# A change to a kernel

A Trainium2 kernel in raw Bass. Each change is traced through the code before it is run; then its result is given, and at the end why.

## The inputs

From the reference program:

~~~python
D_MODEL = 1024
BATCH = 1
SEQ = 1024
DEPTH = 1
N_Q_HEADS = 8
N_KV_HEADS = 2
HEAD_DIM = 64
Q_GROUP = N_Q_HEADS // N_KV_HEADS
ATTN_WIDTH = N_Q_HEADS * HEAD_DIM
KV_WIDTH = N_KV_HEADS * HEAD_DIM
WINDOW = 128
BLOCK = 128
N_BUCKETS = 32
MAX_DISTANCE = 128
NEG_INF = -1e30
SSM_WIDTH = D_MODEL // 2
SSM_GROUP = 16
SSM_GROUPS = SSM_WIDTH // SSM_GROUP
SSM_STATE = 64
DT_MIN = 1e-3
DT_MAX = 1e-1
N_BRANCHES = 2
D_FF = 4 * D_MODEL
IN_WIDTH = ATTN_WIDTH + 2 * KV_WIDTH + SSM_WIDTH + N_BRANCHES * D_MODEL
SPLITS = (ATTN_WIDTH, ATTN_WIDTH + KV_WIDTH, ATTN_WIDTH + 2 * KV_WIDTH,
          ATTN_WIDTH + 2 * KV_WIDTH + SSM_WIDTH, ATTN_WIDTH + 2 * KV_WIDTH + SSM_WIDTH + D_MODEL)
RMS_EPS = 1e-6
CHUNK = 128
A_GROUPS = 8
A_WIDTH = 512
A_HEAD = A_WIDTH // A_GROUPS
B_WIDTH = 512
CONV_WIDTH = 3
C_WIDTH = 512
POOL_WINDOWS = (2, 4, 8, 16)
C_GROUP = C_WIDTH // len(POOL_WINDOWS)
IN_TOTAL = 3 * A_WIDTH + 4 * B_WIDTH + 2 * C_WIDTH + 3 * D_MODEL
LN_EPS = 1e-5
def setup_inputs(seed=0):
    out = dict(first_inputs(seed))
    for name, value in second_inputs(seed + 1).items():
        if name != "x":
            out[name + "_2"] = value
    return out
def setup_inputs(seed=0):
    import zlib
    import numpy as np
    out = dict(_drawn_inputs(seed))
    spreads = {}
    factors = {'sinks': 6.553, 'lam_re': 8.0}
    for name, (base, spread) in spreads.items():
        noise = np.random.default_rng([zlib.crc32(name.encode()), seed]).standard_normal(out[name].shape)
        drawn = base * np.exp(spread * noise) if base else spread * noise
        out[name] = __import__('jax').numpy.asarray(drawn.astype(out[name].dtype))
    for name, factor in factors.items():
        out[name] = (out[name] * factor).astype(out[name].dtype)
    return out
~~~

## The kernel

This version passes the check below. Parts that the changes do not touch are left out, as marked.

~~~python
import concourse.bass as bass
from concourse import mybir
from contextlib import ExitStack
import numpy as np
P = 128
SEQ, D = 1024, 1024
KD = D // P
MT = SEQ // P
HALF = SEQ // 2
HEADS, KV, HD = 8, 2, 64
BUCKETS, WINDOW, MAXD = 32, 128, 128
G, C, NS = 32, 16, 64
# ... lines 13 to 21 left out
RMS_EPS, LN_EPS = 1e-6, 1e-5
NEG = -1e30
ROWLEN = 3 * P
A_U, A_V, A_Z, B_X, B_B, B_C, B_Z, C_X, C_Z, G_A, G_B, G_C = [0, 512, 1024, 1536, 2048, 2560, 3072, 3584, 4096,
                                                              4608, 5632, 6656]
UNITS16 = [(n, g) for n in range(MT) for g in range(KV)]
PANELS = []
def pair(name, n, dmas=1):
    for i in range(0, n, 2):
        PANELS.append(([(name, i), (name, i + 1)], dmas))
def single(name, n):
    for i in range(n):
        PANELS.append(([(name, i)], 1))
pair("q", 4, 2)
pair("kv", 2)
pair("u", 4)
pair("g", 32)
pair("at", 8, 2)
pair("gl", 4)
# ... lines 41 to 52 stand in the diff
pair("fi", 4)
seven_panels(RUNS[0])
for _i in range(LAST_HIDDEN, 4 * FCH, 2):
    PANELS.append(([("fi", _i), ("fi", _i + 1)], 1))
pair("au", 4)
single("v2w", 2)
pair("az", 4)
seven_panels(RUNS[1])
PANELS.append(([("plw", 0)], 0))
pair("cx", 4)
pair("cz", 4)
MERGE_ORDER = "cab"
for _n in MERGE_ORDER:
    pair(_n + "p", 8)
PANELS.append(([("w3", i) for i in range(4)], 0))
WHOLE = ("wo", "v2w", "w3", "plw", "P")
DEPTH_K = {"at": KW, "gl": KW, "sb": KW, "ap": KW, "bp": KW, "cp": KW}
UNIT, PANEL_OF, LAST_OF, LOADED, RING, RING_KEYS = {}, {}, [], [], {}, []
_sum, SLOT, _slots = [0, 0], [], []
# ... lines 72 to 83 left out
for _i in range(2):
    _order.remove(("wo", _i))
    _order.insert(_order.index(("sb", 5 + _i)) + 1, ("wo", _i))
for _i in range(4):
    _order.remove(("w3", _i))
    _order.insert(_order.index(("bp", min(5 + _i, 7))) + 1 + (_i == 3), ("w3", _i))
_order.remove(("plw", 0))
_order.insert(_order.index(("cx", 1)) + 1, ("plw", 0))
# ... lines 92 to 116 left out
def seven_fills(run, banks):
    return [(("P", p, j), banks[p % 2]["abc".index("acabaca"[j])]) for p in run[0] for j in range(7)]
FILLS += [(("fi", t), "A%d" % (t % 2)) for t in range(4)]
FILLS += seven_fills(RUNS[0], (("A0a", "A0b", "X1a"), ("X0a", "X0b", "X1b")))
FILLS += [(("fi", t), "A%d" % (t % 2)) for t in range(LAST_HIDDEN, 4 * FCH)]
# ... lines 122 to 147 left out
for _n, _load in enumerate(LOADS):
    if _n < 4:
        _slot, PLACE[_load] = _n, None
    elif _load[0] == 3 and _load[2] == (0, 0):
# ... lines 152 to 172 left out
TAIL += [("az", 0), ("az", 1), ("sg", 0), ("az", 2), ("sg", 1), ("az", 3), ("sg", 2), ("sg", 3)]
FILLS += [(key, ("X0", "X1", "A0", "A1")[i % 4]) for i, key in enumerate(TAIL)]
FILLS += seven_fills(RUNS[1], (("X1a", "X1b", "A0a"), ("A1a", "A1b", "X0a")))
POOLED = [("cx", t) for t in range(4)] + [("cz", 0), ("cz", 1), ("pl", 0), ("cz", 2), ("pl", 1), ("cz", 3), ("pl", 2), ("pl", 3)]
# ... lines 177 to 182 left out
FIRST_HOME = {n: 2 * (RING[n, 2] % 2) for r, n, k in RUNS}
# ... lines 184 to 207 left out
def hybrid_kernel(nc, io, out):
# ... lines 209 to 212 left out
    with ctx:
# ... lines 214 to 332 left out
        def psum(key):
# ... lines 334 to 336 left out
            h = "ab".index(b[2])
# ... lines 338 to 345 left out
        w_hi, w_lo, tile_done = sem("w_hi"), sem("w_lo"), sem("tile_done")
# ... lines 347 to 376 left out
        a_sum, w_sum, step_done = sem("hidden_sum"), sem("out_weights_sum"), sem("out_step")
# ... lines 378 to 393 left out
        fg_in, xr3_in = rows1_in, xr1_in
        W3_IN = (id_in, pre1_in, wo_in, pl_in)
        block = ctx.enter_context(nc.Block())
        def filled(eng, key):
            eng.wait_ge(tile_done, DONE[key])
        def freed(eng, key):
            eng.wait_ge(evicted[BUF[key]], TURN[key] + 1)
        def perm(t):
            return t.rearrange("p (h t) -> p t h", t=TAU)
        def unperm(t):
            return t.rearrange("p (t h) -> p t h", t=TAU)
        def in_time(t):
            return t.rearrange("p (h t) -> p h t", t=TAU)
        def by_time(t):
            return t.rearrange("p (t h) -> p h t", t=TAU)
        def unit_of(t, key, i):
            if key[0] == "q":
                return t.rearrange("p k (a j d) -> p k a j d", a=2, j=2)[:, :, :, i, :]
            return t[:, :, i * P:(i + 1) * P]
        def unit_home(t, key):
            return t.rearrange("p k (a d) -> p k a d", a=2) if key[0] == "q" else t
        def seven_home(t, p, j):
            q = (7 * p + j + FIRST_HOME[run_of(p)[1]]) % 4
            return t[:, q // 2, KW * (q % 2):KW * (q % 2) + KW, :]
        def seven_weights(p, j):
            quarter = raw[:, SLOT[PANEL_OF["P", p, 0][0]]]
            return (quarter[:, 0:KW, 0:P], S1[:], S2[:], quarter[:, KW:KD, 0:P], S3[:], S4[:],
                    quarter[:, KW:KD, P:2 * P])[j]
        STORED1 = (48, 48, 32)
# ... lines 423 to 429 stand in the diff
                eng.wait_ge(a_sum, 4 * (u // 2) + (4 if u % 2 else 3))
        slot_in = [(merge_in[i], 64 if i < 3 else 32) for i in range(5)] + [(u_in[i], 16) for i in range(2)] + [(g_out[0], 256)]
        sums_out, kept_in = [(m_out[i], 64) for i in range(2)], y_out
        def landed(eng, load):
            if load[0] == 3 and load[2] == (0, 0):
                eng.wait_ge(kept_in[load[1] % 2], 16 * 2 * TAU + 16 * (load[1] // 2 + 1))
                return
            i, n = LANDED_AT[load]
            eng.wait_ge(slot_in[i][0], slot_in[i][1] + 16 * n)
        def sums_stored(eng, q):
            eng.wait_ge(sums_out[q % 2][0], sums_out[q % 2][1] + 16 * (q // 2 + 1))
        def load_home(load):
            j, c, what = load
            if PLACE[load] is not None:
                return ring[PLACE[load]][:]
            if j == 3:
                return kept[c][:]
            return (H2R if what == "hidden" else W2R)[:, j]
        def out_weights(s):
# ... lines 449 to 467 left out
        def _(sp):
# ... lines 469 to 632 left out
            def fi_panel(t):
                panel(("fi", t), wf1[:, :, P * t:P * (t + 2)])
            fi_panel(0)
            for m in range(2, MT):
# ... lines 637 to 642 left out
                if m == 3:
                    fi_panel(2)
            def seven_panel(p, w, col):
                panel(("P", p, 0), w[:, :, col:col + 256])
            def h_store(T):
                S, i = stage[T % 3], T // 2
                sp.wait_ge(hs_ready, T + 1)
                if T % 2:
                    sp.dma_start(a_scr[5:7, i].rearrange("a p c -> p a c"), S[:].rearrange("p (a c) -> p a c", a=2)
                                 ).then_inc(x1_out[T % 3], 16)
                else:
                    sp.dma_start(a_scr[0, i], S[:, HALF:SEQ]).then_inc(x1_out[T % 3], 16)
            def sum_store(q):
                sp.wait_ge(a_sum, 4 * q + 4)
                sp.dma_start(a_scr[1:5, q].rearrange("a p c -> p a c"), SB[q % 2][:]).then_inc(sums_out[q % 2][0], 16)
# ... lines 658 to 671 left out
                else:
                    src = wf2[what[0]][:, 4 * c:4 * c + 4, W4 * what[1]:W4 * (what[1] + 1)]
                sp.dma_start(load_home(load), src).then_inc(slot_in[i][0], 16)
            def out_loads(*steps):
                for load in LOADS:
                    if load[:2] in steps and not (load[0] == 3 and load[2] == (0, 0)):
                        out_load(load)
            def kept_load(c):
                if c >= 2:
                    sp.wait_ge(kept_in[c % 2], 16 * 2 * TAU + 16 * (c // 2))
                sp.dma_start(kept[c][:], wf2[0][:, 4 * c:4 * c + 4, 0:W4]).then_inc(kept_in[c % 2], 16)
            def x1_in(m):
                sp.dma_start(xr2[m][:], x1_scr[m * P:(m + 1) * P, :]).then_inc(x_in[m], 16)
            for p in RUNS[0][0]:
                seven_panel(p, wf1, 2 * P * (p + 2))
                h_store(2 * p)
                h_store(2 * p + 1)
                if p:
                    sum_store(p - 1)
# ... lines 691 to 712 stand in the diff
            sp.wait_ge(w_lo, UNIT["fi", 4 * FCH - 1] + 1)
            sp.dma_start(post2[:], bass.AP(io["norm_mlp_post"].tensor, 0, [[0, P], [1, D]])).then_inc(rows2_in, 16)
            sp.dma_start(pre3[:], bass.AP(io["norm_g_2"].tensor, 0, [[0, P], [1, D]])).then_inc(rows2_in, 16)
            for c in range(CHUNKS):
                out_loads((2, c))
                kept_load(c)
                out_loads((3, c))
            for c in range(CHUNKS):
                out_loads((4, c))
            def sums_past(c):
                sp.wait_ge(w_sum, SUM_NO[STEP[4, c]])
            out_loads((5, 0))
            sums_past(3)
            for m in range(4):
                x1_in(m)
            panel(("au", 0), w2[:, :, A_U:A_U + 256])
            x1_in(4)
            x1_in(5)
            out_loads(*((5, c) for c in (1, 2, 3)), *((6, c) for c in range(CHUNKS)))
# ... lines 732 to 749 left out
            sp.dma_start(cnt[:], bass.AP(io["window_scale"].tensor, 0, [[0, P], [1, KW * 16]]).rearrange(
                "p (t w) -> p t w", t=KW)).then_inc(block2_in, 16)
            panel(("v2w", 1), w2[:, :, A_V + 256:A_V + 512])
            def pair_panels(name, col):
                for i in range(2):
                    panel((name, 2 * i), w2[:, :, col + 256 * i:col + 256 * (i + 1)])
            def second_panel(p):
                kind, i, n = SEVEN[p]
                seven_panel(p, w2, (G_A, G_B, G_C)[i] + 256 * n if kind == "g" else (B_X, B_C, B_B, B_Z)[n] + 256 * i)
            def gate_store(p):
                kind, i, n = SEVEN[p]
                sp.wait_ge(stage_done, 3 * p + 3)
                freed(sp, ("P", p, 6))
                for h in range(2):
                    row, t = D * i + 256 * n + P * h, stage_of(p, h)
                    sp.dma_start(g2_scr[row:row + P, :], stage[t % 3][:]).then_inc(x1_out[t % 3], 16)
            def b_store(i):
                for h in range(2):
                    sp.wait_ge(b_product, 2 * i + h + 1)
# ... lines 769 to 784 stand in the diff
                row = D * "abc".index(s) + P * f
                sp.dma_start(dst, g2_scr[row:row + P, :]).then_inc(signal, 16)
            sp.wait_ge(w_lo, UNIT[last] + 1)
            assert state[0] == PANEL_AT["plw", 0]
            state[0] += 1
            sp.dma_start(PLR[:], io["w_pool_2"].rearrange("o g c d -> c (o g) d")).then_inc(pl_in, 16)
            pair_panels("cx", C_X)
            b_store(1)
            for i in range(3):
                staged(sp, i, (19, 19, 18)[i])
            filled(sp, last)
            for f in range(KW):
                gate_load("c", f, M[:, f, :], gate_in2)
            panel(("cz", 0), w2[:, :, C_Z:C_Z + 256])
            for f in range(KW, KD):
                gate_load("c", f, M[:, f, :], gate_in2)
            panel(("cz", 2), w2[:, :, C_Z + 256:C_Z + 512])
            def merge_panel(s, i):
                wp = io["w_p%s_2" % s].rearrange("o (k p) n -> p (o k) n", p=P)
# ... lines 804 to 864 left out
        def _(act):
# ... lines 866 to 871 left out
                if n == "plw":
                    return PLH[:]
                if n == "v2w":
                    return V2WH[:, :, 256 * i:256 * (i + 1)]
                return W3H[:, :, 256 * i:256 * (i + 1)]
            def hi(key):
                assert UNIT[key] == state[0], key
                state[0] += 1
                p, i = PANEL_OF[key]
                if p in HOME:
                    if key[0] == "w3":
                        act.wait_ge(W3_IN[key[1]], 32)
                    else:
                        act.wait_ge(*{("wo", 0): (wo_in, 16), ("wo", 1): (sink_in, 32), ("plw", 0): (pl_in, 16)}[key])
                else:
                    act.wait_ge(w_in_s[SLOT[p]], LOADED[p])
                if key in RING:
                    r, kb = RING[key], DEPTH_K.get(key[0], KD)
                    if r >= 2:
                        filled(act, RING_KEYS[r - 2])
                    for run, name, follow_keys in RUNS:
                        if key in follow_keys:
                            filled(act, ("P", run[-1], 4 + 2 * follow_keys.index(key)))
                    A(unit_home(WH[:, r % 2, 0:kb, :], key), unit_of(raw[:, SLOT[p], 0:kb, :], key, i),
                      ACT.Copy).then_inc(w_hi, 1)
                else:
                    src = raw[:, SLOT[p]]
                    if p in HOME:
                        src = WOR[:, :, 256 * i:256 * (i + 1)] if key[0] == "wo" else PLR[:] if key[0] == "plw" else W3R[:, :, 256 * i:256 * (i + 1)]
                    A(whole_home(key), src, ACT.Copy).then_inc(w_hi, 1)
            def follow(key):
                r = RING[key] + 1
                if r < len(RING_KEYS) and UNIT[RING_KEYS[r]] == state[0]:
                    hi(RING_KEYS[r])
            def seven_hi(p, j):
                key = ("P", p, j)
                assert UNIT[key] == state[0], key
                state[0] += 1
                run, name = run_of(p)[:2]
                q = 7 * (p - run[0]) + j
                if j in (0, 3, 6):
                    act.wait_ge(w_in_s[SLOT[PANEL_OF[key][0]]], LOADED[PANEL_OF[key][0]])
                else:
                    act.wait_ge(s_made, 4 * p + {1: 1, 2: 2, 4: 3, 5: 4}[j])
                filled(act, (name, 2 + q // 2) if q < 4 else ("P", run[0] + (q - 4) // 7, (q - 4) % 7))
                A(seven_home(WH, p, j), seven_weights(p, j), ACT.Copy).then_inc(w_hi, 1)
# ... lines 918 to 1122 left out
            for m in range(MT):
# ... lines 1124 to 1127 left out
                if m == 3:
                    hi(("fi", 0))
                if m == 4:
                    hi(("fi", 1))
            t1_high(6)
            t1_high(7)
            def sum_high(run, n):
                act.wait_ge(t_raw, (1, 2, 2, 3)[n] if run == 0 else 3 + (1, 2, 4, 4)[n])
                A(TH[n][:], TR[n][:], ACT.Copy).then_inc(t_high, 1)
            def seven_act(p, j):
                kind, i, n = SEVEN[p]
                key = ("P", p, j)
                if j in (0, 1, 2):
                    filled(act, key)
                    if p != run_of(p)[0][0]:
                        freed(act, ("P", p - 1, 3 + j))
                    A((c1, c5, c2)[j][:], psum(key), ACT.Copy).then_inc(evicted[BUF[key]], 1)
                if j == 6 and (kind != "b" or n in (0, 3)):
# ... lines 1146 to 1151 left out
                    elif n == 0:
# ... lines 1153 to 1156 left out
                    A(dst[:, 0:HALF], psum(key), func).then_inc(evicted[BUF[key]], 1)
            def seven_func(p, j):
                kind, i, n = SEVEN[p]
                if kind == "b" and n != 3:
                    return
                h = int(j == 4)
                dst = stage[stage_of(p, h) % 3][:] if kind != "b" else Y[:, 2 * (1 - i) + h, :]
                dst = dst[:, 0:HALF] if j == 3 else dst[:, HALF:SEQ]
                freed(act, ("P", p, j))
                A(dst, dst, {"f": ACT.Relu, "g": ACT.Sigmoid, "b": ACT.Silu}[kind]
                  ).then_inc(b_silu if kind == "b" else stage_done, 1)
            def seven_run(r, last_sum):
                run, name, follow_keys = RUNS[r]
                for p in run:
                    for j in range(7):
                        seven_act(p, j)
                        if last_sum and p == run[0] and j == 0:
                            last_sum()
                            sum_high(r, 3)
                        q = 7 * p + j + 4
                        if q < 7 * run.stop:
                            seven_hi(q // 7, q % 7)
                        elif j in (4, 6):
                            hi(follow_keys[j // 2 - 2])
                        if j >= 4:
                            seven_func(p, j - 1)
            def hidden_stage(T):
                filled(act, ("fi", T))
                if T == 0:
                    freed(act, ("t1", 7))
                    for i in range(3):
                        act.wait_ge(x1_out[i], STORED1[i])
                staged(act, T % 3, T // 3)
                summed_past(act, T)
                A(stage[T % 3][:], psum(("fi", T)), ACT.Relu).then_inc(evicted[BUF["fi", T]], 1)
            hi(("fi", 2))
            hidden_stage(0)
            sum_high(0, 0)
            hi(("fi", 3))
            sum_high(0, 1)
            sum_high(0, 2)
            hidden_stage(1)
            seven_hi(0, 0)
            seven_hi(0, 1)
            sum_high(0, 3)
            hidden_stage(2)
            seven_hi(0, 2)
            hidden_stage(3)
            seven_hi(0, 3)
            seven_run(0, None)
            def split_high(s):
                j, c = STEPS[s]
# ... lines 1209 to 1215 stand in the diff
                    step_past(act, s - 2)
                landed(act, (j, c, "hidden"))
                A(high, out_hidden(s), ACT.Copy).then_inc(out_hi, 1)
                if last:
                    act.wait_ge(out_lo, 2 * s)
                if j in SUMMED:
                    act.wait_ge(w_sum, SUM_NO[s])
                else:
                    landed(act, (j, c, WEIGHT_OF[j]))
                A(w_high, out_weights(s), ACT.Copy).then_inc(out_hi, 1)
            def product_copies(j, row, n):
                for m in range(4):
                    filled(act, ("S", j, m))
                    if j == 0 and m == 0:
                        for i in range(3):
                            staged(act, i, (11, 11, 10)[i])
                        for q in (14, 15):
                            sums_stored(act, q)
                    A(F[:, row + m, W4 * n:W4 * (n + 1)], psum(("S", j, m)), ACT.Copy).then_inc(evicted[BUF["S", j, m]], 1)
            def f_square(m):
                for n in range(2):
                    freed(act, ("S", (4, 2, 6, 5)[2 * (m // 4) + n], m % 4))
                    if m == 0 and n == 0:
                        act.wait_ge(sqB, MT)
                    mean_square(2 * m + n, F[:, m, W4 * n:W4 * (n + 1)], junk_c[:], (ssC0, ssC1)[n][:, m:m + 1], sqC)
            def x2_square(m):
                act.wait_ge(x2_made, m + 1)
                act.dma_start(x2_scr[m * P:(m + 1) * P, :], xr2[m][:]).then_inc(x2_out[m], 16)
# ... lines 1244 to 1257 stand in the diff
                    product_copies(0, 4, 0)
                if s == STEP[2, 0]:
                    product_copies(1, 4, 1)
                if s == STEP[4, 0]:
                    product_copies(3, 0, 0)
                r = s - STEP[5, 0] - 1
                if 0 <= r - 1 < 4:
                    x2_square(r - 1)
                if -1 <= r < 3:
                    f_square(r + 1)
                if 0 <= r - 3 < 3:
                    t2_high(r - 3)
                if r == 5:
                    act.wait_ge(xn2, 4)
                    for m in range(4):
                        act.wait_ge(x2_out[m], 16)
                    hi(("au", 0))
                    hi(("au", 1))
            t2_high(3)
# ... lines 1277 to 1298 left out
            hi(("az", 0))
            gelu_u(2)
            filled(act, ("ws", 0))
            A(wst[:], psum(("ws", 0)).rearrange("p (g t) -> p g t", g=8), ACT.Copy).then_inc(evicted[BUF["ws", 0]], 1)
            sum_high(1, 0)
            hi(("az", 1))
            gelu_u(3)
            for m in range(MT):
                filled(act, ("v2", m))
                A(V2[:, m, :], psum(("v2", m))[:, 0:W4], ACT.Gelu_apprx_tanh).then_inc(evicted[BUF["v2", m]], 1)
                if m == 4:
                    sum_high(1, 1)
            for t in range(4):
                filled(act, ("az", t))
                if t:
                    act.wait_ge(a_product, t)
                if t == 0:
                    filled(act, ("v2", MT - 1))
                A(Ga[:], psum(("az", t)), ACT.Silu).then_inc(evicted[BUF["az", t]], 1)
# ... lines 1318 to 1325 stand in the diff
            for i in range(3):
                staged(act, i, (19, 19, 18)[i])
            act.wait_ge(vec_out, 128)
            for key in POOLED:
                if key[0] != "pl":
                    hi(RING_KEYS[RING[key] + 2])
                j = key[1]
                if key[0] != "pl":
                    filled(act, key)
                if key[0] == "cx":
                    A(Y[:, j, :], psum(key), ACT.Copy).then_inc(evicted[BUF[key]], 1)
                    act.wait_ge(c_pooled, j + 1)
                    A(BH[:, j, :], Gm[:, 2 + j % 2, :], ACT.Copy).then_inc(branch_hi, 1)
                elif key[0] == "cz":
                    A(Y[:, j, :], psum(key), ACT.Silu).then_inc(evicted[BUF[key]], 1)
                else:
                    freed(act, key)
                    A(BH[:, j, :], Gm[:, j, :], ACT.Copy).then_inc(branch_hi, 1)
            def high_m(f):
# ... lines 1345 to 1374 left out
        def _(dve):
# ... lines 1376 to 1392 left out
            def lo(key):
                assert UNIT[key] == state[0], key
                state[0] += 1
                p, i = PANEL_OF[key]
                dve.wait_ge(w_hi, UNIT[key] + 1)
                if key in RING:
                    r, kb = RING[key] % 2, DEPTH_K.get(key[0], KD)
                    TT(unit_home(WL[:, r, 0:kb, :], key), unit_of(raw[:, SLOT[p], 0:kb, :], key, i),
                       unit_home(WH[:, r, 0:kb, :], key).bitcast(f32), ALU.subtract).then_inc(w_lo, 1)
                else:
                    high, low = whole_home(key)
                    src = raw[:, SLOT[p]]
                    if p in HOME:
                        src = WOR[:, :, 256 * i:256 * (i + 1)] if key[0] == "wo" else PLR[:] if key[0] == "plw" else W3R[:, :, 256 * i:256 * (i + 1)]
                    TT(low, src, high.bitcast(f32), ALU.subtract).then_inc(w_lo, 1)
            def seven_lo(p, j):
                key = ("P", p, j)
                assert UNIT[key] == state[0], key
                state[0] += 1
                dve.wait_ge(w_hi, UNIT[key] + 1)
                TT(seven_home(WL, p, j), seven_weights(p, j), seven_home(WH, p, j).bitcast(f32), ALU.subtract).then_inc(w_lo, 1)
            def seven_sums(p, ns):
                panel = PANEL_OF["P", p, 0][0]
                quarter = raw[:, SLOT[panel]]
                w11, w12 = quarter[:, 0:KW, 0:P], quarter[:, KW:KD, 0:P]
                w21, w22 = quarter[:, 0:KW, P:2 * P], quarter[:, KW:KD, P:2 * P]
                if ns[0] == 0:
                    dve.wait_ge(w_in_s[SLOT[panel]], LOADED[panel])
                for n in ns:
                    if n == 1 or n == 3:
                        dve.wait_ge(s_made, 4 * p + (1 if n == 1 else 3))
                    dst, left, right, op = ((S1, w21, w22, ALU.add), (S2, S1[:], w11, ALU.subtract), (S3, w11, w21, ALU.subtract),
                                            (S4, w12, S2[:], ALU.subtract))[n]
                    TT(dst[:], left, right, op).then_inc(s_made, 1)
# ... lines 1427 to 1641 left out
            for m in range(MT):
# ... lines 1643 to 1654 left out
                if m == 3:
                    lo(("fi", 0))
                if m == 4:
                    lo(("fi", 1))
# ... lines 1659 to 1671 left out
            def seven_dve(p, j):
                kind, i, n = SEVEN[p]
# ... lines 1674 to 1707 left out
            def b_gate(p, h):
                i = SEVEN[p][1]
# ... lines 1710 to 1716 left out
            def hidden_square(T):
                if T < 4 or T >= LAST_HIDDEN:
                    freed(dve, ("fi", T))
                else:
                    p, h = (T - 4) // 2, T % 2
                    dve.wait_ge(stage_done, 3 * p + 3)
                    if h:
                        freed(dve, ("P", p, 6))
                S = stage[T % 3][:]
                TT(S, S, S, ALU.mult).then_inc(hs_ready, 1)
            def hidden_sum(q, n):
                E, O, S = stage[2 * q % 3], stage[(2 * q + 1) % 3], SB[q % 2]
                first, second = slice(0, HALF), slice(HALF, SEQ)
                if n == 0:
                    dve.wait_ge(hs_ready, 2 * q + 1)
                    if q >= 2:
                        sums_stored(dve, q - 2)
                if n == 1:
                    dve.wait_ge(hs_ready, 2 * q + 2)
                if n >= 2:
                    dve.wait_ge(a_sum, 4 * q + n)
                dst, left, right, op = ((2, E[:, second], E[:, first], ALU.subtract), (0, E[:, first], O[:, first], ALU.add),
                                        (1, S[:, 0], E[:, second], ALU.subtract), (3, O[:, second], S[:, 1], ALU.subtract))[n]
                TT(S[:, dst], left, right, op).then_inc(a_sum, 1)
            def seven_run(r):
                run, name, follow_keys = RUNS[r]
                for p in run:
                    kind, i, n = SEVEN[p]
                    for j in range(7):
                        if j in (3, 4, 5) or j == 6 and kind == "b" and n in (1, 2):
                            seven_dve(p, j)
                        q = 7 * p + j + 4
                        if q < 7 * run.stop:
                            seven_lo(q // 7, q % 7)
                        elif j in (4, 6):
                            lo(follow_keys[j // 2 - 2])
                        if r == 1 and p == run[0] and j == 1:
                            token_sum(3, 3)
                        if kind == "f" and j < 2 and p > run[0]:
                            hidden_square(stage_of(p - 1, j))
                        if kind == "f" and j in (1, 2, 3, 6):
                            hidden_sum(p + 1, (1, 2, 3, 6).index(j))
                        if p + 1 < run.stop and kind == "f" and 2 <= j < 6:
                            seven_sums(p + 1, (j - 2,))
                        if p + 1 < run.stop and kind != "f" and j in (2, 3):
                            seven_sums(p + 1, ((0, 1), (2, 3))[j - 2])
                        if kind == "b" and n == 1 and j == 6:
                            after(last[0])
                            last[0] = convolve(2 * i, 1)
                        if kind == "b" and n == 2 and j == 0:
                            freed(dve, ("P", p - 1, 6))
                            last[1] = convolve(2 * i + 1, 2)
                            after(last[0])
                            convolve(2 * i, 0)
                        if kind == "b" and n == 2 and j == 1:
                            after(last[1])
                            last[1] = convolve(2 * i + 1, 1)
                            after(last[1])
# ... lines 1775 to 1789 left out
            lo(("fi", 2))
            link(TT(TD[2][:], quarter(XBH, 1, 1), quarter(XBL, 1, 1), ALU.add))
            TT(TR[2][:], TD[2][:], TD[0][:], ALU.subtract).then_inc(t_raw, 1)
            hidden_square(0)
            dve.wait_ge(t_raw, 1)
            TT(TR[1][:], TR[2][:], TD[1][:], ALU.add).then_inc(t_raw, 1)
            lo(("fi", 3))
# ... lines 1797 to 1801 left out
            hidden_square(1)
            dve.wait_ge(t_raw, 3)
            seven_sums(0, (0, 1))
            seven_lo(0, 0)
            seven_lo(0, 1)
            sum_low(1, 2)
            for n in range(4):
                hidden_sum(0, n)
            seven_lo(0, 2)
            seven_sums(0, (2, 3))
            sum_low(2, 3)
            seven_lo(0, 3)
            sum_low(3, 4)
            hidden_square(2)
            hidden_square(3)
            seven_run(0)
            def split_low(s):
                j, c = STEPS[s]
                high, low, w_high, w_low = out_homes(s)
                dve.wait_ge(out_hi, 2 * s + 1)
                TT(low, out_hidden(s), high.bitcast(f32), ALU.subtract).then_inc(out_lo, 1)
                dve.wait_ge(out_hi, 2 * s + 2)
                TT(w_low, out_weights(s), w_high.bitcast(f32), ALU.subtract).then_inc(out_lo, 1)
# ... lines 1825 to 1832 left out
                other = {1: (0, c, (0, 0)), 2: (2, c, (0, 1)), 3: (2, c, (1, 1)), 4: (3, c, (0, 0))}[j]
                if j == 1:
                    landed(dve, other)
                TT(dst, dst, load_home(other), ALU.add if j == 3 else ALU.subtract).then_inc(w_sum, 1)
            def part(row, n):
                return F[:, row, W4 * n:W4 * (n + 1)]
            def join(j, m, dst, other):
                filled(dve, ("S", j, m))
                TT(dst, psum(("S", j, m)), other, ALU.add).then_inc(evicted[BUF["S", j, m]], 1)
            def f_scale(m):
                rstd("fo", m)
                link(STT(F[:, m, :], F[:, m, :], frC[:, m:m + 1], post2[:], ALU.mult, ALU.mult))
                dve.wait_ge(x_in[m], 32)
                TT(xr2[m][:], xr2[m][:], F[:, m, :], ALU.add).then_inc(x2_made, 1)
            def x2_norm(m):
                rstd("x2", m)
                STT(F[:, m, :], xr2[m][:], frD[:, m:m + 1], pre3[:], ALU.mult, ALU.mult).then_inc(xn2, 1)
            def t2_low(m):
                xt_low("t2", m, XBL[:, m // 4, :, tok(m)], XBH[:, m // 4, :, tok(m)])
# ... lines 1852 to 1872 stand in the diff
            for s in range(2, len(STEPS)):
                r = s - STEP[5, 0] - 1
                split_low(s)
                if s + 1 < len(STEPS) and STEPS[s + 1][0] in SUMMED:
                    weights_sum(s + 1)
                if s == STEP[4, 0]:
                    for m in range(4):
                        freed(dve, ("S", 3, m))
                        join(2, m, part(m, 1), part(m, 0))
                if s == STEP[4, 1]:
                    for m in range(4):
                        freed(dve, ("S", 1, m))
                        differences[0] = mark(TT(part(m, 0), part(m, 0), part(4 + m, 1), ALU.subtract))
                if r == -1:
                    dve.wait_ge(rows2_in, 32)
                    after(differences[0])
                    for m in range(4):
                        join(4, m, part(m, 0), part(m, 0))
                if 1 <= r < 5:
# ... lines 1892 to 1933 left out
            def token_sum(n, step, spare=None):
# ... lines 1935 to 1938 left out
                elif step == 1:
                    TT(TR[n][:], side(n, 0, True), side(n, 1, True), ALU.subtract).then_inc(dchain, 1)
                    chain[0] += 1
                elif step == 2:
# ... lines 1943 to 1954 left out
            lo(("az", 0))
            token_sum(0, 3)
            lo(("az", 1))
# ... lines 1958 to 1973 left out
            def a_gate(t):
                freed(dve, ("az", t))
                freed(dve, ("au", t))
                TT(Y[:, t, :], Y[:, t, :], Ga[:], ALU.mult).then_inc(a_product, 1)
            def a_space(t):
                filled(dve, ("sg", t))
                if t:
                    dve.wait_ge(sg_mul, t)
                TT(Sa[:].rearrange("p (n t) -> p n t", n=MT), psum(("sg", t)).rearrange("p (n t) -> p n t", n=MT),
                   bsb[:, t:t + 1, :].to_broadcast([P, MT, P]), ALU.add).then_inc(evicted[BUF["sg", t]], 1)
                freed(dve, ("sg", t))
                dve.wait_ge(a_product, t + 1)
                TT(Y[:, t, :], Y[:, t, :], Sa[:], ALU.mult).then_inc(sg_mul, 1)
            filled(dve, ("az", 0))
            token_sum(3, 0, TD[2])
            a_gate(0)
            lo(("az", 2))
            token_sum(3, 1)
            a_gate(1)
            lo(("az", 3))
            after(chain[0])
# ... lines 1995 to 2015 stand in the diff
                b_gate(RUNS[1][0][-1], h)
            for i in range(3):
                staged(dve, i, (19, 19, 18)[i])
            lo(("plw", 0))
            def pool_low(j):
                dve.wait_ge(branch_hi, 4 + j + 1)
                TT(BL[:, j, :], Gm[:, j, :], BH[:, j, :].bitcast(f32), ALU.subtract).then_inc(branch_lo, 1)
            for key in POOLED:
                j = key[1]
                if key[0] == "pl":
                    dve.wait_ge(branch_lo, 4)
                    filled(dve, ("pl", j))
                    freed(dve, ("cz", j))
                    STT(Gm[:, j, :], psum(("pl", j)), psc[:, j:j + 1], Y[:, j, :], ALU.mult, ALU.mult
                        ).then_inc(evicted[BUF["pl", j]], 1)
                    if j:
                        pool_low(j - 1)
                    continue
                lo(RING_KEYS[RING[key] + 2])
                Yj = Y[:, j, :]
                if key[0] == "cx":
# ... lines 2037 to 2120 left out
        def _(pe):
# ... lines 2122 to 2409 left out
            first_half(("fi", 0), xb, "t1", 0)
            t1_turn(6)
            first_half(("fi", 1), xb, "t1", 0, range(6))
            t1_turn(7)
            first_half(("fi", 1), xb, "t1", 0, range(6, KD))
# ... lines 2415 to 2418 left out
            end(half_passes(("fi", 0), xb, 1, lambda: None, token_lows), ("fi", 0))
            end(first_half(("fi", 1), xb, "t1", 1), ("fi", 1))
# ... lines 2421 to 2425 left out
            def seven(p):
                run = run_of(p)[0]
                for j in range(7):
                    key = ("P", p, j)
                    if p - run[0] < 2 and j < 2:
# ... lines 2431 to 2433 left out
                    if p == run[0] and j in (1, 2, 4, 6):
# ... lines 2435 to 2473 left out
            tile(("fi", 2), xb)
            tile(("fi", 3), xb)
            for p in RUNS[0][0]:
                seven(p)
            for T in range(LAST_HIDDEN, 4 * FCH):
                if T == LAST_HIDDEN:
                    for b in ("A0a", "A0b"):
                        free_of(b, ("fi", T))
                tile(("fi", T), xb)
# ... lines 2483 to 2535 left out
            tile(("az", 0), xb)
            for t in range(1, 4):
                tile(("az", t), xb)
                space_tile(t - 1)
            space_tile(3)
            for p in RUNS[1][0]:
                seven(p)
            for t in range(4):
                for b in (("X1a", "X1b"), ("A0a",), ("X0a",), ("A1a", "A1b"))[t]:
                    free_of(b, ("cx", t))
                tile(("cx", t), xb)
# ... lines 2547 to 2788 left out
~~~

## The check

Each version is built for the chip and then run in the instruction-level simulator with its race detector on. The run must end, and the outputs must be finite and agree with the reference within bounds. A version can fail by a data race, a semaphore race, a deadlock, NaN or inf, wrong values, a read of memory that it has not written, or a refusal by the build. The simulator fills memory that was never written with NaN and refuses most reads of bytes that still belong to an earlier tile. The race detector takes semaphore waits and drains, with what follows from them, as order. Queue order serves between TensorE's matmuls and transposes, except in the row-tile case below; on another engine it does not order a compute instruction's write after an earlier compute instruction's read, whatever the distance. It also counts as data races, when nothing orders them, two engines on one PSUM bank and 32-partition quadrant, reads included; two matmuls from different row tiles of one tiling mode into one bank and quadrant; and two Pool instructions in which different Q7 cores both read or both write the same 16 partitions, the cores being counted from each operand's start partition. A wait on an engine's compute instruction covers its earlier compute instructions. Most reads of SBUF or PSUM bytes last written under another tensor's name are refused, padding included.

## Change 1, to the kernel above

~~~diff
--- before.py
+++ after.py
@@ -41,12 +41,12 @@
 pair("sb", 8)
 PANELS.insert(-1, ([("wo", 0), ("wo", 1)], 0))
 PANELS += [([("wo", i)], 1) for i in (2, 3)]
-SEVEN = [("f", i, 0) for i in range(2, 14)]
+SEVEN = [("f", i, 0) for i in range(2, 15)]
 SEVEN += [("g", s, i) for s in range(3) for i in range(4)] + [("b", i, kind) for i in range(2) for kind in range(4)]
-LAST_HIDDEN = 28
-RUNS = ((range(0, 12), "fi", (("fi", LAST_HIDDEN), ("fi", LAST_HIDDEN + 1))), (range(12, 32), "az", (("cx", 0), ("cx", 1))))
+LAST_HIDDEN = 30
+RUNS = ((range(0, 13), "fi", (("fi", LAST_HIDDEN), ("fi", LAST_HIDDEN + 1))), (range(13, 33), "az", (("cx", 0), ("cx", 1))))
 def run_of(p):
-    return RUNS[p >= 12]
+    return RUNS[p >= 13]
 def seven_panels(run):
     for p in run[0]:
         PANELS.append(([("P", p, j) for j in range(7)], 1))
@@ -423,7 +423,7 @@
         def staged(eng, i, n):
             eng.wait_ge(x1_out[i], STORED1[i] + 16 * n)
         def stage_of(p, h):
-            return (4 if p < 12 else 8) + 2 * p + h
+            return (4 if p < 13 else 6) + 2 * p + h
         def summed_past(eng, t):
             u = t - 3
             if 0 <= u < 32:
@@ -691,22 +691,18 @@
             fi_panel(LAST_HIDDEN)
             h_store(LAST_HIDDEN - 4)
             h_store(LAST_HIDDEN - 3)
-            sum_store(11)
-            fi_panel(LAST_HIDDEN + 2)
             sum_store(12)
+            sum_store(13)
             h_store(LAST_HIDDEN - 2)
             h_store(LAST_HIDDEN - 1)
-            filled(sp, ("P", 11, 6))
+            filled(sp, ("P", 12, 6))
             out_loads((0, 0))
-            sum_store(13)
+            sum_store(14)
             out_loads((1, 0))
             h_store(LAST_HIDDEN)
-            h_store(LAST_HIDDEN + 1)
-            sum_store(14)
-            h_store(LAST_HIDDEN + 2)
             filled(sp, ("fi", 4 * FCH - 1))
             out_loads((0, 1), (1, 1))
-            h_store(LAST_HIDDEN + 3)
+            h_store(LAST_HIDDEN + 1)
             sum_store(15)
             out_loads((0, 2), (1, 2))
             out_loads((0, 3), (1, 3))
@@ -769,16 +765,16 @@
                     row = P * (2 * i + h)
                     sp.dma_start(bv_scr[row:row + P, :], Y[:, 2 * i + h, :]).then_inc(vec_out, 16)
             pair_panels("az", A_Z)
-            second_panel(12)
             second_panel(13)
+            second_panel(14)
             for t in range(4):
                 sp.wait_ge(sg_mul, t + 1)
                 sp.dma_start(av_scr[t * P:(t + 1) * P, :], Y[:, t, :]).then_inc(vec_out, 16)
             for p in RUNS[1][0][2:]:
-                if p == 30:
+                if p == 31:
                     b_store(0)
                 second_panel(p)
-                if p - 2 < 24:
+                if p - 2 < 25:
                     gate_store(p - 2)
             last = ("P", len(SEVEN) - 1, 6)
             def gate_load(s, f, dst, signal):
@@ -1209,7 +1205,7 @@
                 high, low, w_high, w_low = out_homes(s)
                 last = s == len(STEPS) - 1
                 if s < 2:
-                    filled(act, ("P", 11, 6))
+                    filled(act, ("P", 12, 6))
                 elif last:
                     act.wait_ge(out_lo, 2 * s - 1)
                 else:
@@ -1244,14 +1240,10 @@
                 mean_square(0, xr2[m][:], F[:, m, :], ssD[:, m:m + 1], sqD)
             def t2_high(m):
                 xt_high("t2", m, XBH[:, m // 4, :, tok(m)])
-            hi(("fi", LAST_HIDDEN + 2))
+            split_high(0)
             hidden_stage(LAST_HIDDEN)
-            hi(("fi", LAST_HIDDEN + 3))
+            split_high(1)
             hidden_stage(LAST_HIDDEN + 1)
-            split_high(0)
-            split_high(1)
-            hidden_stage(LAST_HIDDEN + 2)
-            hidden_stage(LAST_HIDDEN + 3)
             for s in range(2, len(STEPS)):
                 split_high(s)
                 if s == STEP[2, 0] - 1:
@@ -1318,8 +1310,8 @@
                 if t < 2:
                     hi(("az", t + 2))
                 else:
-                    seven_hi(12, 2 * t - 4)
-                    seven_hi(12, 2 * t - 3)
+                    seven_hi(13, 2 * t - 4)
+                    seven_hi(13, 2 * t - 3)
             sum_high(1, 2)
             seven_run(1, lambda: act.wait_ge(sg_mul, 4))
             hi(("plw", 0))
@@ -1852,21 +1844,14 @@
             for T in (LAST_HIDDEN - 2, LAST_HIDDEN - 1):
                 hidden_square(T)
             for n in range(4):
-                hidden_sum(13, n)
-            lo(("fi", LAST_HIDDEN + 2))
-            hidden_square(LAST_HIDDEN)
-            hidden_sum(14, 0)
-            lo(("fi", LAST_HIDDEN + 3))
-            hidden_square(LAST_HIDDEN + 1)
-            for n in range(1, 4):
                 hidden_sum(14, n)
+            split_low(0)
             weights_sum(1)
             dve.wait_ge(w_sum, 1)
-            split_low(0)
+            hidden_square(LAST_HIDDEN)
+            hidden_sum(15, 0)
             split_low(1)
-            hidden_square(LAST_HIDDEN + 2)
-            hidden_sum(15, 0)
-            hidden_square(LAST_HIDDEN + 3)
+            hidden_square(LAST_HIDDEN + 1)
             for n in range(1, 4):
                 hidden_sum(15, n)
             differences = [0]
@@ -1995,21 +1980,21 @@
             TT(TR[3][:], TR[3][:], TD[2][:], ALU.add).then_inc(t_raw, 1)
             a_space(0)
             token_sum(2, 0)
-            seven_sums(12, (0, 1))
+            seven_sums(13, (0, 1))
             a_gate(2)
-            seven_lo(12, 0)
-            seven_lo(12, 1)
+            seven_lo(13, 0)
+            seven_lo(13, 1)
             token_sum(2, 1)
             a_space(1)
             token_sum(2, 2)
-            seven_sums(12, (2,))
+            seven_sums(13, (2,))
             a_gate(3)
             a_space(2)
-            seven_lo(12, 2)
-            seven_lo(12, 3)
+            seven_lo(13, 2)
+            seven_lo(13, 3)
             a_space(3)
             token_sum(2, 3)
-            seven_sums(12, (3,))
+            seven_sums(13, (3,))
             dve.wait_ge(vec_in, 48)
             seven_run(1)
             for h in range(2):
~~~

### Trace

1. Hunks in order.
 - SEVEN/RUNS/LAST_HIDDEN: "f" panels go from 12 to 13, run 0 becomes `range(0, 13)`, run 1 `range(13, 33)`, plain hidden tiles become 30 and 31. This touches PANELS, FILLS (banks by `p % 2`), and the quarters of WH/WL.
 - `stage_of`: the split moves to 13 and the offset to 6.
 - SP after run 0: one `fi_panel`, sum stores renumbered, two hidden stores fewer.
 - SP second run: 13, 14, 31 and 25 in place of 12, 13, 30 and 24.
 - `split_high`: waits for `("P", 12, 6)`.
 - ACT after run 0: `split_high(0)` and `split_high(1)` interleave with the two remaining hidden stages.
 - ACT and DVE before run 1: `seven_hi(13, ..)`, `seven_lo(13, ..)`, `seven_sums(13, ..)`.
 - DVE after run 0: sums 14 and 15 and the splits are rearranged.

2. Panel count. Before: 12 seven-panels and two fi pairs, 14 in all. After: 13 and one pair, 14 again. Later panels keep their numbers. SEVEN has 13 + 12 + 8 = 33 entries, matching `range(13, 33)`. Closed.

3. Stage numbering. `4 + 2 * p + h` for p = 0 gives 4, 5; for p = 12 it gives 28, 29; plain tiles take 30, 31; p = 13 gives `6 + 26` = 32. Gates p = 13..24 end at 55. Tiles 0..55 modulo 3 give 19, 19, 18 stores, which agrees with `(19, 19, 18)`; hidden tiles 0..31 give 11, 11, 10. `stage_done` counts three per non-b panel, so `3 * p + 3` still holds at p = 13. Closed.

4. Sum stores. The loop `if p: sum_store(p - 1)` now ends with sum 11, and SP then stores 12, 13, 14, 15. DVE makes sum `p + 1` inside panel p, so panel 12 makes 13; the tail makes 14 and 15. Tiles 28, 29 belong to q = 14, and 30, 31 to q = 15. `summed_past(30)` has u = 27 and waits for 56; for 31, u = 28 waits for 59. DVE reaches 60 before `split_low(0)`. Closed.

5. Could the rearranged tail deadlock? ACT's `split_high(0)` needs loads (0, 0), which SP issues after storing sums 12 and 13 and tiles 28 and 29. These depend on panel 12 and its squares, not on `hidden_stage(30)`. SP's `sum_store(14)` needs a_sum 60, which DVE gives before `split_low(0)`. DVE's `weights_sum(1)` needs load (1, 0), issued right after that store. `hidden_square(30)` then waits on ACT's `hidden_stage(30)`, which precedes `split_high(1)`; `split_high(1)` waits for w_sum, raised before that square. No cycle in the printed lines.

6. PSUM banks. Run 0 now ends at p = 12, parity 0, in A0a, A0b, X1a, and fi 30 goes into A0. PE has `for b in ("A0a", "A0b"): free_of(b, ("fi", T))`, which covers that overlap if `free_of` looks up the last fill; its body is left out. Run 1 begins with odd p, so A1a, A1b, X0a come first. The lines guarding its first panels, 2431-2433, are left out; no finding is rested on them.

7. Weight homes in run 0. `q = (7 * p + j + FIRST_HOME[...]) % 4` selects a quarter of WH and WL; let F be FIRST_HOME. The printed FIRST_HOME makes F the first quarter of fi 2's slot. Panels start at quarter F + 7p mod 4. Steady state: `seven_hi` waits for the product four earlier, which used the same quarter, so that recurrence is sound for 13 panels too.

8. First trips of run 0: p = 0, j = 0, 1 use F, F+1, waiting for fi 2; j = 2, 3 use F+2, F+3, waiting for fi 3. These agree with the slots of fi 2 and fi 3. Closed.

9. End of run 0. Previously p = 11: 77 mod 4 = 1, so j = 3, 4, 5, 6 used F, F+1, F+2, F+3. The follow key 0 takes the slot of fi 2 (two ring keys later, same parity), quarters F, F+1, and the wait `filled(act, ("P", run[-1], 4 + 2 * follow_keys.index(key)))` on j = 4 covered both. Now p = 12: 84 mod 4 = 0, so j = 3, 4, 5, 6 use F+3, F, F+1, F+2. Is fi 30 still covered?

10. fi 30 has ring number RING["fi", 3] + 1, because P keys are in `WHOLE` and take no ring number, and fi 28, 29 no longer exist as ring keys. Its slot is again fi 2's, quarters F and F+1, full depth KD = 8 (fi is not in DEPTH_K). `hi(("fi", 30))` waits for `filled` on fi 2 and on P(12, 4). Quarter F was j = 4: covered. Quarter F+1 holds the weights of j = 5, which PE multiplies after j = 4. Nothing waits for P(12, 5).

11. Could another wait close it? ACT issues `hi(follow_keys[0])` at j == 4 of panel 12. Its earlier calls in that panel are `seven_act` for j = 0..2, which wait for products 0..2, `seven_hi` up to j = 6 (the last, q = 90, at j = 2), whose `filled` wait is product (12, 2), and nothing at j = 3. The wait for the raw panel concerns the DMA. `seven_func(12, 3)` comes after `hi` in the same trip. So the ACT copy into `WH[:, r % 2, 0:8]` is unordered against PE's reads for (12, 5). On TensorE, matmuls complete in program order, as the Trainium skill's TensorE page states, so completion of j = 4 says nothing about j = 5.

12. The low halves follow. `lo(("fi", 30))` waits only for `w_hi` and writes WL quarters F, F+1, also under product (12, 5). Follow key fi 31 takes F+2, F+3 and waits for j = 6 (F+2) and hence j = 3 too: sound.

13. Run 1 has the mirrored shift. p = 13: 91 mod 4 = 3, so j = 0 goes to F+3, in the slot of az 3, yet q = 0 waits for `("az", 2)`. ACT issues `seven_hi(13, 0)` in trip t = 2 after `filled(act, ("az", 2))`, while PE's az 3 tile still reads that slot. At the end p = 32: 224 mod 4 = 0, j = 5 sits in F+1, and cx 0 waits only for j = 4. Two more instances of the fault.

14. Ranking. The tail of run 0 comes first: an ACT write to WH, then a DVE write to WL, against PE reads with no semaphore between them. The missing order exists on every schedule, so the race detector should report it at fi 30 before any wrong result is compared. Overwritten weights would also corrupt hidden tile 28 or 29, but later. No build refusal or deadlock appears in the printed lines. The forecast is a data race, because 13 panels of seven products do not fill a whole number of four-quarter turns.

Verdict before the run: it fails with a data race (chance of passing: 4 in 100).

### Result

The version failed with a data race.

~~~text
RaceCondition: Single-core race (core 0)
WRITE(WH_51) without proper synchronization with prior op READ(WH_51) which is PE instruction #4051, but this WRITE is only synchronized with PE instructions through #4049.
Prior Instruction I-11427 :  PE Matmult out=[dt.float32@X1_set:[[1024, 128], [1, 512]]] in=[dt.float32r@XBL_142_set+6144:[[8192, 128], [1, 512]], dt.float32r@WH_51_set+512:[[2048, 128], [1, 128]]] start_tensor_calc=False stop_tensor_calc=False tile_size=(128, 128) tile_position=(0, 0) 
Current Instruction I-2516 : ACT Activation wait:S[tile_done]>=245 out=[dt.float32r@WH_51_set:[[2048, 128], [1, 1024]]] in=[dt.float32@raw_49_set:[[4096, 128], [256, 8], [1, 128]], 0, 1, 0] func=ActivationFunctionType.Copy  update:S[w_hi]++1
~~~

## Trying a fix

Steps 9 to 11 found it: ACT #2516 writes WH elements 0 to 1023, waiting on `tile_done` 245, which covers PE through #4049; #4051 still reads quarter 1 at +512. The repair needs product (12, 5) there, and a run-relative `FIRST_HOME` for both slips of step 13.

~~~diff
--- before.py
+++ after.py
@@ -181,5 +181,5 @@
 BUF = dict(FILLS)
 TURN, COUNT = {}, {}
-FIRST_HOME = {n: 2 * (RING[n, 2] % 2) for r, n, k in RUNS}
+FIRST_HOME = {n: (2 * (RING[n, 2] % 2) - 7 * r[0]) % 4 for r, n, k in RUNS}
 for _key, _buf in FILLS:
     TURN[_key] = COUNT.get(_buf, 0)
@@ -888,5 +888,5 @@
                     for run, name, follow_keys in RUNS:
                         if key in follow_keys:
-                            filled(act, ("P", run[-1], 4 + 2 * follow_keys.index(key)))
+                            filled(act, ("P", run[-1], max(j for j in range(3, 7) if (7 * (len(run) - 1) + j) // 2 % 2 == follow_keys.index(key))))
                     A(unit_home(WH[:, r % 2, 0:kb, :], key), unit_of(raw[:, SLOT[p], 0:kb, :], key, i),
                       ACT.Copy).then_inc(w_hi, 1)
~~~

For 13 panels the wait becomes j = 5 for fi 30 and 6 for fi 31; for 20 it stays 4 and 6, and run 1 again starts in az 2's quarters. DVE follows through `w_hi`. Product (12, 5) needs nothing ACT issues after the new wait, so no deadlock shows. The risk is a fault the first one hid: the swapped bank parity of run 1 against left-out lines 2431-2433, or the homes of the early splits. Chance of passing: 71 in 100.

The patched version failed with a data race.

~~~text
RaceCondition: Single-core race (core 0)
READ(W2R_161) without proper synchronization with prior op WRITE(W2L_158) which is DVE instruction #692, but this READ is only synchronized with DVE instructions through #690.
Prior Instruction I-5331 : DVE TensorTensor wait:S[out_split_hi]>=2 out=[dt.float32r@W2L_158_set:[[4096, 128], [1, 2048]]] in=[dt.float32@W2R_161_set:[[4096, 128], [1, 2048]], dt.float32@W2H_157_set:[[4096, 128], [1, 2048]]] op=AluOpType.subtract  update:S[out_split_lo]++1
Current Instruction I-5334 : DVE TensorTensor wait:S[merge1_loaded]>=80 out=[dt.float32@W2R_161_set+2048:[[4096, 128], [1, 2048]]] in=[dt.float32@W2R_161_set+2048:[[4096, 128], [1, 2048]], dt.float32@W2R_161_set:[[4096, 128], [1, 2048]]] op=AluOpType.subtract  update:S[out_weights_sum]++1
  Fil
~~~

### A second try, on top of the first

The race on WH is gone, and one that it hid now shows. DVE #692 is `split_low(0)` writing `W2L` elements 0 to 2047. `weights_sum(1)`, in the same printed run of lines, then reads `W2R` elements 0 to 2047 and is ordered only through #690. That the detector pairs the two names means, likely, that `W2L` lies on `W2R`: the low part replaces its own raw weights. The sum for step 1 subtracts load (0, 0) from load (1, 0), so it needs the raw values. Before the change `weights_sum(1)` and the wait on `w_sum` preceded `split_low(0)`; the change hoisted the split above both. A wait between them would order the race and still subtract a low part. The repair has to supply the old order: sum, wait, split.

~~~diff
--- before.py
+++ after.py
@@ -1846,7 +1846,7 @@
             for n in range(4):
                 hidden_sum(14, n)
-            split_low(0)
             weights_sum(1)
             dve.wait_ge(w_sum, 1)
+            split_low(0)
             hidden_square(LAST_HIDDEN)
             hidden_sum(15, 0)
~~~

The sum reads raw weights, and the wait on `w_sum` orders that read before the write of `split_low(0)`. Load (1, 0) follows `sum_store(14)`, whose a_sum of 60 DVE has already raised, so no cycle arises; `split_high(1)` still finds its sum before `hidden_square(30)`. What remains is a third fault in left-out lines, such as the bank guards 2431-2433 of run 1 or the output steps, none of which this run is known to have reached. Chance of passing: 77 in 100.

The patched version passed the check.

The run passes, so both faults are cured in the simulator; the patched version was not run on a chip. No run tested the `FIRST_HOME` hunk alone. `split_low(0)` again waits for the step 1 sum, as before the change. ACT now waits for (12, 5) ahead of `seven_func(12, 3)`; issuing the follow key at j = 5 would avoid that. That `W2L` lies on `W2R` was inferred past left-out lines. "ACT #2516" is wrong: the message has "I-2516", an instruction name, not an ACT count.

## Why change 1 failed

The first fault turns on the rule that a slot's overwrite must wait for its last reader, which the first message bears out. Before the change 7 * 11 = 77 left 1, so quarters 0 and 1 held j = 3 and 4, and the wait for j = 4 covered both. A chip is exposed too: the Trainium skill's architecture overview calls unsynchronised access to the same memory by independent engines a real hazard.

The second fault has the rule of an in-place split: every reader of the raw weights must come before the low part is written over them. The order of `weights_sum(1)`, the wait on `w_sum` and then `split_low(0)` protected it.

The trace in hindsight. Steps 9 to 11 decide the first race, and they hold. Step 10 took the slot of fi 30 from ring lines that are left out; the first message confirms it. Step 6 left the guards of run 1's first panels open; the patched version keeps the changed bank order, so the simulator accepts them. Step 5 looked for a cycle with `split_low(0)` ahead of `weights_sum(1)` and did not ask what the split overwrites; that order was the second data race, and the patched version has them the other way round. The WL overwrite of step 12 and both faults of step 13 were reported by no run. The patched version has none of them: run 1 again starts in quarter F, and `lo` follows `hi` through `w_hi`.

To carry over. When a change alters how many items pass through a rotating set of weight homes, or where a run starts, recompute modulo the number of homes which item last reads each home at the run's first and last trips, and check that the next writer's wait covers that item, by naming it or a later one whose completion implies it. When it also moves a split that may write in place, check that every reader of the raw values is still ordered before the write.
